# A change to a kernel

A Trainium2 kernel in raw Bass for eight cores. Each change is traced through the code before it is run; then its result is given, and at the end why.

## The inputs

From the reference program:

~~~python
D_MODEL = 2048
BATCH = 4
SEQ = 2048
DEPTH = 1
PLE_DIM = 256
EPS = 1e-6
NEG = -1e30
POOL_WIDTH = D_MODEL // 2
POOL_WINDOWS = (2, 4, 8, 16)
POOL_GROUPS = len(POOL_WINDOWS)
POOL_GROUP_DIM = POOL_WIDTH // POOL_GROUPS
HEAD_DIM = 128
N_HEADS = (D_MODEL // 2) // HEAD_DIM
N_KV_GROUPS = 2
HEADS_PER_GROUP = N_HEADS // N_KV_GROUPS
NSA_WIDTH = N_HEADS * HEAD_DIM
KV_WIDTH = N_KV_GROUPS * HEAD_DIM
N_BRANCH = 3
IN_WIDTH = POOL_WIDTH + NSA_WIDTH + 6 * KV_WIDTH + N_HEADS * N_BRANCH
ATTN_SCALE = HEAD_DIM ** -0.5
CMP_BLOCK = 32
CMP_STRIDE = 16
CMP_HIDDEN = 128
SEL_BLOCK = 64
N_SELECT = 16
SEL_QCHUNK = 32
WINDOW = 512
WIN_QBLOCK = 128
ROPE_THETA = 500000.0
ROPE_DIM = HEAD_DIM // 4
D_FF = -(-8 * D_MODEL // (3 * 256)) * 256
kernel_name = "hymba_pool_nsa_swiglu_ple"
def setup_inputs(seed: int = 0) -> dict:
    key = jax.random.key(seed)
    ks = jax.random.split(key, 24)
    f32 = jnp.float32
    L = DEPTH
    def nrm(k, shape, scale):
        return jax.random.normal(k, shape, f32) * scale
    def gain(k, shape):
        return 1.0 + 0.02 * jax.random.normal(k, shape, f32)
    return {
        'x': jax.random.normal(ks[0], (BATCH, SEQ, D_MODEL), f32),
        'p': jax.random.normal(ks[1], (DEPTH, BATCH, SEQ, PLE_DIM), f32),
        'in_norm_g': gain(ks[2], (L, D_MODEL)),
        'w_in': nrm(ks[3], (L, D_MODEL, IN_WIDTH), D_MODEL ** -0.5),
        'pool_w': nrm(ks[4], (L, POOL_GROUPS, POOL_GROUP_DIM, POOL_GROUP_DIM), POOL_GROUP_DIM ** -0.5),
        'pool_scale': gain(ks[5], (L, POOL_WIDTH)),
        'cmp_k_pe': nrm(ks[6], (L, CMP_BLOCK, HEAD_DIM), 0.02),
        'cmp_k_w1': nrm(ks[7], (L, CMP_BLOCK * HEAD_DIM, CMP_HIDDEN), (CMP_BLOCK * HEAD_DIM) ** -0.5),
        'cmp_k_w2': nrm(ks[8], (L, CMP_HIDDEN, HEAD_DIM), CMP_HIDDEN ** -0.5),
        'cmp_v_pe': nrm(ks[9], (L, CMP_BLOCK, HEAD_DIM), 0.02),
        'cmp_v_w1': nrm(ks[10], (L, CMP_BLOCK * HEAD_DIM, CMP_HIDDEN), (CMP_BLOCK * HEAD_DIM) ** -0.5),
        'cmp_v_w2': nrm(ks[11], (L, CMP_HIDDEN, HEAD_DIM), CMP_HIDDEN ** -0.5),
        'w_out': nrm(ks[12], (L, D_MODEL, D_MODEL), D_MODEL ** -0.5),
        'ffn_norm_g': gain(ks[13], (L, D_MODEL)),
        'w_gate': nrm(ks[14], (L, D_MODEL, D_FF), D_MODEL ** -0.5),
        'w_up': nrm(ks[15], (L, D_MODEL, D_FF), D_MODEL ** -0.5),
        'w_down': nrm(ks[16], (L, D_FF, D_MODEL), D_FF ** -0.5),
        'ple_norm_g': gain(ks[17], (L, D_MODEL)),
        'w_ple_gate': nrm(ks[18], (L, D_MODEL, D_MODEL), D_MODEL ** -0.5),
        'w_ple_proj': nrm(ks[19], (L, PLE_DIM, D_MODEL), PLE_DIM ** -0.5),
        'final_norm_g': gain(ks[20], (D_MODEL,)),
    }
~~~

## The kernel

This version passes the check below. Parts that the changes do not touch are left out, as marked.

~~~python
import numpy as np
from contextlib import ExitStack
import concourse.bass as bass
import concourse.mybir as mybir
from concourse.bass_utils import run_bass_kernel_spmd
F32 = mybir.dt.float32
BF16 = mybir.dt.bfloat16
AF = mybir.ActivationFunctionType
ALU = mybir.AluOpType
BIG = 1.0e30
SCALE = 128.0 ** -0.5
ARENA_BYTES = 212000
X_ORDER = [0, 1, 4, 6, 12, 2, 3, 5, 7, 13, 14, 15, 8, 9, 10, 11]
NQ_FF = [(0, 12), (12, 22), (22, 34), (34, 44)]
class Signal:
    def __init__(self, sem, counts, counted):
        self.sem = sem
        self.counts = counts
        self.counted = counted
        self.n = 0
    def up(self, point):
        self.n += 1
        self.counts[point] = self.n
        return self.sem, 1
    def landed(self, point):
        self.n += 16
        self.counts[point] = self.n
        return self.sem, 16
    def at(self, point):
        return self.sem, self.counts[point] if self.counted else 1
class Arena:
    def __init__(self, nc, nbytes):
        self.nbytes = nbytes
        self.t = nc.alloc_sbuf_tensor("arena", [128, nbytes // 4], F32)
# ... lines 35 to 51 left out
    def __init__(self, arena, start, end, name=""):
        self.a = arena
        self.p = start
        self.end = end
        self.name = name
    def take(self, shape, dtype=F32, parts=128):
        n = int(np.prod(shape)) * (2 if dtype == BF16 else 4)
        n = (n + 31) // 32 * 32
        off = self.p
        self.p += n
        assert self.p <= self.end, ("carver overflow", self.name, self.p, self.end)
        return self.a.view(off, shape, dtype, parts)
def plan_projection():
    plan = []
# ... lines 66 to 68 left out
    begun, moved = [], []
    def bank(group, b=None):
        if b is None:
            b = turn[0] % 5
            turn[0] += 1
        before = tenant.get(b)
        tenant[b] = group
        return b, before
    def outer(kind, lts, banks, dcs):
        plan.append(("mm", kind, tuple(lts), tuple(banks), tuple(dcs)))
    def ev_a(kind, lt, b):
        sl = None
        if kind != 1:
            sl = stages[0] % 2
            stages[0] += 1
        plan.append(("eva", kind, lt, b, sl, stages[0] - 1))
        return sl, stages[0] - 1
    def ev_b(kind, lt, sl, nth):
        if kind != 1:
            plan.append(("evb", kind, lt, sl, nth))
    def step(new=None):
        done = None
        if begun:
            kind, lt, b = begun.pop(0)
            done = (kind, lt) + ev_a(kind, lt, b)
        if moved:
            ev_b(*moved.pop(0))
        if done is not None:
            moved.append(done)
        if new is not None:
            begun.append(new)
    def proj(kind, lt, extra=()):
        b, before = bank((kind, lt))
        outer(kind, (lt,), ((b, before),), range(16))
        step((kind, lt, b))
        plan.extend(extra)
    t4 = (0, 1, 2, 3)
    b0 = [bank((0, lt), lt) for lt in t4]
    b1 = [bank((1, lt), 4 + lt) for lt in range(3)]
    for j in range(8):
        plan.append(("prep", 0, j))
        outer(0, t4, b0, (2 * j, 2 * j + 1))
        if j >= 4:
            outer(1, t4[0:3], b1, (2 * j - 8, 2 * j - 7))
        if j == 3:
            plan.append(("consts", 0))
    plan.append(("stat1", 0))
    outer(1, t4[0:3], b1, range(8, 16))
    e = [(0, lt) + ev_a(0, lt, lt) for lt in (0, 1)]
    for lt in range(3):
        ev_a(1, lt, 4 + lt)
    ev_b(*e[0])
    ev_b(*e[1])
    plan.append(("prep", 1, 0))
    e += [(0, lt) + ev_a(0, lt, lt) for lt in (2, 3)]
    outer(1, (3,), (bank((1, 3), 0),), range(16))
    ev_a(1, 3, 0)
    prepared = {(1, 0)}
    turn[0] = 1
    def prep(ch, j):
        if ch < 4 and (ch, j) not in prepared:
            prepared.add((ch, j))
            return [("prep", ch, j)]
        return []
    for ch in (1, 2, 3):
        lts = [4 * ch + i for i in range(4)]
        banks = [bank((0, lt)) for lt in lts]
        for j in range(8):
            plan.extend(prep(ch, j))
            if ch == 1 and j < 2:
                ev_b(*e[2 + j])
            outer(0, lts, banks, (2 * j, 2 * j + 1))
            if j == 0:
                step()
        if ch == 1:
            plan.append(("consts", 1))
        b = bank((1, lts[0]))
        outer(1, lts[0:1], (b,), range(0, 6))
        plan.append(("stat1", ch))
        begun.extend((0, lt, bb[0]) for lt, bb in zip(lts, banks))
        step()
        outer(1, lts[0:1], (b,), range(6, 16))
        step((1, lts[0], b[0]))
        plan.extend(prep(ch + 1, 0))
        spread = {2: ([("diag", 0)], [("bcast", 0), ("diag", 1)], [("bcast", 1)]),
                  3: ([("diag", 2)], [("bcast", 2), ("diag", 3)], [("bcast", 3)])}.get(ch, ([], [], []))
        proj(1, lts[1], spread[0])
        plan.extend(prep(ch + 1, 1))
        proj(1, lts[2], prep(ch + 1, 2) + spread[1])
        step()
        proj(1, lts[3], prep(ch + 1, 3) + spread[2])
# ... lines 160 to 163 left out
    for lt in range(16):
# ... lines 165 to 168 left out
        b, before = bank((5, i))
# ... lines 170 to 177 left out
FRATE = 80.0 / 150.0
AHEAD = 3
def plan_attention():
# ... lines 181 to 187 left out
        at = {}
# ... lines 189 to 204 left out
    for gi in range(4):
        for q in range(4):
            for cc in range(2):
                n = (gi * 4 + q) * 2 + cc
                fill += [("u0", n), ("u1", n)]
                if cc == 1 and waiting:
                    fill.append(("yp", waiting.pop(0)))
            waiting.append(gi * 4 + q)
    fill.append(("yp", waiting.pop(0)))
    plan = []
# ... lines 215 to 231 left out
    def on7(what):
        plan.append(what + (held7[0],))
        held7[0] = what
# ... lines 235 to 275 left out
    plan = []
    later = []
    count = {"n": 0, "sq": 0, "mid": 0, "norm": 0, "gu": 0, "dn": 0, "ss": 0, "gs": 0, "out": 0}
    def take(key):
        count[key] += 1
        return count[key] - 1
    def square(first):
        if first is None:
            return None
        return (take("sq"), "last" if first == "last" else "first" if first else take("mid"))
    def nsum(pc):
        return lambda: plan.append(("ns", take("norm"), pc))
    def nscale(pc, gi, out=False):
        def f():
            k = count["norm"] - 1
            base = None
            if out:
                base = count["out"]
                count["out"] += 16
            plan.append(("nb", k, pc))
            later.extend(("nx", k, pc, gi, m, base) for m in range(16))
        return f
    def flush():
        plan.extend(later)
        del later[:]
    def blocks(todo, hooks, rate=2):
        for i, f in enumerate(todo):
            f()
            plan.extend(later[:rate])
            del later[:rate]
            for h in hooks.get(i, ()):
                h()
    def o_block(q, mm, t):
        def f():
            m = X_ORDER[q * 4 + mm]
            plan.append(("o", take("n"), q, mm, m, t, square("last" if q == 3 and mm == 3 else q == 0 and mm == 0)))
        return f
# ... lines 313 to 318 left out
    def g_block(g, half, ci, t):
        def f():
            n = take("n")
            take("n")
            gu_last[g] = n
            plan.append(("g", n, g, half, ci, t, take("ss")))
        return f
    def load_gu(g):
        plan.append(("ldg", g, gu_last.get(g - 2)))
    def load_dn(fq, mq):
        k = take("dn")
        plan.append(("ldd", k, fq, mq, dn_last.get(k - 2)))
        return k
    def d_block(k, fq, mq, mm, t, sq):
        def f():
            n = take("n")
            dn_last[k] = n
            c0, c1 = NQ_FF[fq]
            plan.append(("d", n, k, mm, mq * 4 + mm, t, c1 - c0, square(sq(mq * 4 + mm))))
        return f
    for fq, (c0, c1) in enumerate(NQ_FF):
# ... lines 340 to 370 left out
    def f_block(q, mm, pc):
        def f():
            n = take("n")
            take("n")
            m = q * 4 + mm
            plan.append(("f", n, q, mm, m, pc, take("gs"), square("last" if m == 15 else m == 0)))
        return f
# ... lines 378 to 395 left out
NPG = 6
GRP = [(0, 3), (3, NPG), (NPG, 9), (9, 12), (12, 16)]
PIECES = {0: (0, 0, 512), 1: (1, 0, 512), 2: (1, 0, 256), 3: (1, 256, 512)}
NOT_ = 14
def emit(counts, counted):
    nc = bass.Bass("TRN2", target_bir_lowering=False)
    def din(name, shape):
        return nc.dram_tensor(name, list(shape), F32, kind="ExternalInput").ap()
# ... lines 404 to 433 left out
    out_d = nc.dram_tensor("out", [16, 128, 1024], F32, kind="ExternalOutput").ap()
    st = ExitStack()
    A = Arena(nc, ARENA_BYTES)
    ps = [st.enter_context(nc.psum_tensor(f"ps{i}", [128, 512], F32)) for i in range(8)]
    psb = [p[:].bitcast(BF16) for p in ps]
    def signal(name):
        return Signal(st.enter_context(nc.semaphore(name)), counts.setdefault(name, {}), counted)
    def flat(ap):
        return ap.rearrange("p a b -> p (a b)")
    CONST_END = 26624
    CC = Carver(A, 0, CONST_END, "const")
    tri = CC.take([3, 128], BF16)
    ident = tri[:, 0, :]
# ... lines 447 to 457 left out
    GF_OFF = CC.p
# ... lines 459 to 470 left out
    kcmpT = CC.take([2, 128], BF16)
    vcmp1 = CC.take([2, 164], BF16)
    PC = Carver(A, CONST_END, ARENA_BYTES, "persist")
    Q_OFF = PC.p
    qT = PC.take([2, 8, 4, 128], BF16)
    K_OFF = PC.p
    kall = PC.take([8, 2048], BF16)
    v1 = PC.take([4, 16, 132], BF16)
    YMIX_OFF = PC.p
# ... lines 480 to 484 left out
    SLOT = {"A": T0 + 65536, "B": YMIX_OFF + 16384, "C": Q_OFF}
    END0 = T0 + 65536 + 16384
    xs = [A.view(YMIX_OFF + 4096 * i, [2, 512]) for i in range(4)]
    TK = Carver(A, K_OFF, K_OFF + 16384, "prep")
    sqb = [TK.take([2, 512]) for _ in range(2)]
    acc2 = TK.take([2, 512])
    accF = TK.take([512])
    diag0 = TK.take([4, 128])
    EC = Carver(A, END0, ARENA_BYTES, "end")
    stage = [EC.take([4, 128], BF16) for _ in range(2)]
    rtmp = [EC.take([4, 32]) for _ in range(2)]
    rtmp2 = [EC.take([4, 32]) for _ in range(2)]
    GFC = Carver(A, GF_OFF, GF_OFF + 8192, "gfc")
    rstdB = GFC.take([8, 144])
    hid = GFC.take([3, 256])
    SMC = Carver(A, CC.p, CONST_END, "small")
# ... lines 501 to 505 left out
    kph = kall[:, 4:8].rearrange("p r (l n) -> p r l n", l=16)
# ... lines 507 to 510 left out
    AC = Carver(A, K_OFF + 16384, K_OFF + 32768, "attn")
# ... lines 512 to 516 left out
    PT = [A.view(END0 + 1024 * i, [4, 128], BF16) for i in range(4)]
    HID_OFF = GF_OFF + 4608
# ... lines 519 to 526 left out
    D_END = CONST_END + 65536
# ... lines 528 to 535 left out
    TMP = Carver(A, 768, 12288, "tmp")
    sq = [TMP.take([512]) for _ in range(2)]
    acc = [TMP.take([512]) for _ in range(2)]
    diagr = TMP.take([4, 128])
    sqL = flat(diagr)
    GF = Carver(A, GF_OFF, GF_OFF + 8192, "gf")
# ... lines 542 to 547 left out
    og = A.view(T0, [16, 256], F32)
# ... lines 549 to 563 left out
    l_dn = [signal(f"l_dn{i}") for i in range(2)]
    l_dx = signal("l_dx")
    l_pg = [l_wo[q] for q in range(4)]
    l_pp = [l_wU[q] for q in range(4)]
    d_out = [l_h[k] for k in range(14)]
    d_og = [l_h[14], l_h[15], l_cos, l_sin, l_selb]
    pe_grp, pe_tr, pe_st, pe_bc, pe_cb, pe_hid, pe_co = (signal("pe_" + n) for n in "grp tr st bc cb hid co".split())
    pe_s, pe_c1, pe_pv, pe_yt, pe_neg, pe_u, pe_yp = (signal("pe_" + n) for n in "s c1 pv yt neg u yp".split())
    pe_blk, pe_ns, pe_nb = (signal("pe_" + n) for n in "blk ns nb".split())
    a_sq, a_xg, a_ev, a_rt, a_bc, a_cb, a_hid, a_z, a_gate = (signal("a_" + n) for n in "sq xg ev rt bc cb hid z gate".split())
    a_exp, a_yp, a_sq2, a_ns, a_sg, a_gain, a_bcS = (signal("a_" + n) for n in "exp yp sq2 ns sg gain bcS".split())
    v_xg, v_acc, v_st, v_rsc, v_dg, v_rt, v_rope, v_ev, v_co = (signal("v_" + n) for n in "xg acc st rsc dg rt rope ev co".split())
    v_rs, v_o1, v_o2, v_c1, v_top, v_sel, v_neg, v_yt, v_u, v_fin = (signal("v_" + n) for n in "rs o1 o2 c1 top sel neg yt u fin".split())
    v_add, v_mul, v_nr, v_nd, v_nx, v_fm, v_og = (signal("v_" + n) for n in "add mul nr nd nx fm og".split())
    p_one, p_v1, p_cmp, p_y, p_gelu, p_neg, p_u, p_acc, p_og = (signal("p_" + n) for n in "one v1 cmp y gelu neg u acc og".split())
    P1 = plan_projection()
    P2, end_yt, nbank = plan_attention()
    P3 = plan_rest(end_yt)
    def sync(s):
        def load_x(n):
            s.dma_start(out=flat(xs[n % 4]), in_=xin_d[n]).then_inc(*l_xs[n % 4].landed(n))
        s.dma_start(out=flat(gcol), in_=gcol_d).then_inc(*l_gcol.landed(0))
        for n in range(4):
            load_x(n)
        for step in P1:
            if step[0] == "prep":
                n = step[1] * 8 + step[2]
                if n + 4 < 32:
# ... lines 592 to 603 left out
        def load_h(m):
            s.dma_start(out=flat(hres[m]), in_=xT_d[m]).then_inc(*l_h[m].landed("h"))
        score_of = {}
        value_of = {}
        for step in P2:
# ... lines 609 to 628 left out
        for step in P3:
# ... lines 630 to 641 left out
            elif step[0] == "tail":
                for gi, (m0, m1) in enumerate(GRP):
                    if m0 < NPG:
                        s.wait_ge(*p_og.at(m1 - 1))
                    else:
                        s.wait_ge(*v_og.at(m1 - 1))
                    s.dma_start(out=out_d[m0:m1, :, 768:1024].rearrange("m p t -> p m t"), in_=og[:, m0:m1]).then_inc(*d_og[gi].landed(("og", gi)))
        for n in range(18, 32):
            s.wait_ge(*d_out[n % NOT_].at(("o", n)))
        for gi in range(5):
            s.wait_ge(*d_og[gi].at(("og", gi)))
        s.nop()
    def gpsimd(p):
        p.memset(ones_f, 1.0).then_inc(*p_one.up(0))
        p.memset(nstt[:, 7, :], 1e-6).then_inc(*p_one.up(1))
        def load_w(slot, key):
            w, src = {"A": wA, "B": wB, "C": wC}[slot], wB_d[key]
            for u in range(4):
                p.dma_start(out=flat(w[:, 4 * u:4 * u + 4, :]), in_=src[:, 2048 * u:2048 * (u + 1)]).then_inc(*l_w[slot, u].landed(key))
        load_w("A", 0)
        p.dma_start(out=flat(tri), in_=c_tri_d).then_inc(*l_tri.landed(0))
        load_w("B", 1)
        p.memset(v1[:, :, :, 128:132], 1.0).then_inc(*p_v1.up(0))
        load_w("C", 2)
        for kv, (w1d, w2d, ped) in enumerate([(w1k_d, w2k_d, pek_d), (w1v_d, w2v_d, pev_d)]):
            p.dma_start(out=peT[kv], in_=ped).then_inc(*l_pe[kv].landed(0))
            if kv == 0:
                p.wait_ge(*a_xg.at(31))
                p.wait_ge(*v_xg.at(31))
            p.dma_start(out=flat(w1[kv]), in_=w1d).then_inc(*l_w1[kv].landed(0))
            p.dma_start(out=w2[kv], in_=w2d).then_inc(*l_w2[kv].landed(0))
        p.memset(vcmp1, 0.0).then_inc(*p_cmp.up("v"))
        p.memset(kcmpT, 0.0).then_inc(*p_cmp.up("k"))
        for g in range(2):
            p.wait_ge(*p_cmp.at("v"))
            p.dma_start(out=vcmp1[:, g, 129:161], in_=c_overlap_d).then_inc(*l_ovl[g].landed(0))
            p.wait_ge(*l_ovl[g].at(0))
            p.memset(vcmp1[0:127, g, 128:129], 1.0).then_inc(*p_cmp.up(("one", g)))
        p.wait_ge(*pe_grp.at((0, 15)))
        load_w("A", 3)
        p.wait_ge(*pe_grp.at((1, 15)))
        load_w("B", 4)
        p.dma_start(out=cvalid, in_=c_cvalid_d).then_inc(*l_cval.landed(0))
        p.dma_start(out=flat(Emat), in_=c_E_d).then_inc(*l_E.landed(0))
        for step in P1:
            if step[0] == "hid" and step[2] == 1:
                kv = step[1]
                p.wait_ge(*a_hid.at((kv, 1)))
                p.tensor_tensor(out=y_, in0=y_, in1=x_, op=ALU.mult).then_inc(*p_y.up((kv, 0)))
                p.wait_ge(*p_y.at((kv, 0)))
                p.tensor_tensor(out=y_, in0=y_, in1=x_, op=ALU.add).then_inc(*p_y.up((kv, 1)))
            elif step[0] == "gelu":
                kv = step[1]
                p.wait_ge(*a_z.at(kv))
                for g in range(2):
                    p.tensor_tensor(out=geluT[:, 2 * kv + g, 0:127], in0=z_[:, 127 * g:127 * g + 127], in1=x_[:, 127 * g:127 * g + 127], op=ALU.mult).then_inc(*p_gelu.up((kv, g)))
        p.wait_ge(*p_gelu.at((1, 1)))
        p.dma_start(out=flat(wgates), in_=wG_d).then_inc(*l_wg.landed(0))
        p.wait_ge(*pe_hid.at(1))
        p.dma_start(out=poolw.rearrange("p a b c -> p (a b c)"), in_=poolw_d).then_inc(*l_pw.landed(0))
        p.memset(negT.rearrange("p a b c -> p (a b c)"), 0.0).then_inc(*p_neg.up(0))
        def load_u(c):
            p.dma_start(out=flat(Uc[c % 4]), in_=wU_d[c]).then_inc(*l_wU[c % 4].landed(c))
# ... lines 705 to 707 left out
        for step in P2:
            if step[0] == "u1":
# ... lines 710 to 714 left out
                while sh < 2 << gi:
# ... lines 716 to 719 left out
                    else:
                        p.wait_ge(*p_u.at((n, k - 1)))
                    dst = sbuf2[k % 2]
                    p.tensor_tensor(out=dst[:, :, sh:144], in0=cur[:, :, sh:144], in1=cur[:, :, 0:144 - sh], op=ALU.add).then_inc(*p_u.up((n, k)))
                    cur = dst
                    sh *= 2
# ... lines 726 to 734 left out
        def load_gu(g):
            i = (g % 2) * 2
            p.dma_start(out=flat(wgu[i]), in_=wg_d[g]).then_inc(*l_gu[i].landed(g))
            p.dma_start(out=flat(wgu[i + 1]), in_=wu_d[g]).then_inc(*l_gu[i + 1].landed(g))
# ... lines 739 to 743 left out
        for step in P3:
            if step[0] in ("o", "d", "f"):
                how = step[-1]
                if how is not None and how[1] not in ("first", "last"):
# ... lines 748 to 752 left out
                    if added is not None:
                        p.wait_ge(*p_acc.at(added))
                    added = k
                    p.tensor_tensor(out=a_, in0=a_, in1=sq[k % 2][:, 0:c1 - c0], op=ALU.add).then_inc(*p_acc.up(k))
            elif step[0] == "ldg":
                g, blk = step[1:]
# ... lines 759 to 776 left out
            elif step[0] == "tail":
                p.wait_ge(*a_bcS.at(0))
                for m in range(NPG):
                    p.tensor_tensor(out=og[:, m], in0=hres[m][:, 1, 256:512], in1=bcS, op=ALU.mult).then_inc(*p_og.up(m))
    def scalar(a):
        def square_x(n):
            k = n % 2
            a.wait_ge(*l_xs[n % 4].at(n))
            if n % 8 == 0:
                if n:
                    a.wait_ge(*v_acc.at(("F", n // 8 - 1)))
                a.activation(out=acc2, in_=xs[n % 4], func=AF.Square).then_inc(*a_sq.up(n))
            else:
                if n > 2:
                    a.wait_ge(*v_acc.at(n - 2 if (n - 2) % 8 else n - 4))
                a.activation(out=sqb[k], in_=xs[n % 4], func=AF.Square).then_inc(*a_sq.up(n))
        for step in P1:
            if step[0] == "prep":
                _, ch, j = step
                n = ch * 8 + j
                d = 2 * j + 1
                square_x(n)
                if n == 0:
                    a.wait_ge(*l_gcol.at(0))
                a.activation(out=xg[:, d, ch * 512:(ch + 1) * 512], in_=xs[n % 4][:, 1, :], func=AF.Copy, scale=gcol[:, 3, d:d + 1]).then_inc(*a_xg.up(n))
            elif step[0] == "stat1":
                ch = step[1]
                a.wait_ge(*v_st.at(ch))
# ... lines 805 to 809 left out
            elif step[0] == "eva":
# ... lines 811 to 814 left out
                if kind == 1:
                    if lt == 0:
                        a.wait_ge(*p_v1.at(0))
                    a.activation(out=v1[:, :, lt, 0:128], in_=p4, func=AF.Copy, scale=rsc[:, lt:lt + 1]).then_inc(*a_ev.up((kind, lt)))
                else:
                    if nth >= 2:
                        a.wait_ge(*pe_tr.at(nth - 2))
                    a.activation(out=stage[sl], in_=p4, func=AF.Copy, scale=rsc[:, lt:lt + 1]).then_inc(*a_ev.up((kind, lt)))
            elif step[0] == "bias":
                kv = step[1]
                a.wait_ge(*pe_cb.at(kv))
                a.activation(out=cbias[:, kv, 0:1], in_=ps[7][:, 508 + kv:509 + kv], func=AF.Copy).then_inc(*a_cb.up(kv))
            elif step[0] == "hid" and step[2] == 1:
# ... lines 828 to 831 left out
                else:
                    a.wait_ge(*p_gelu.at((0, 1)))
                a.activation(out=x_, in_=ps[7][:, 0:254], func=AF.Identity, bias=cbias[:, kv, 0:1]).then_inc(*a_hid.up((kv, 0)))
                a.wait_ge(*a_hid.at((kv, 0)))
                a.activation(out=y_, in_=x_, func=AF.Square, scale=0.044715 ** 0.5).then_inc(*a_hid.up((kv, 1)))
            elif step[0] == "gelu":
                kv = step[1]
                a.wait_ge(*p_y.at((kv, 1)))
                a.activation(out=z_, in_=y_, func=AF.Sigmoid, scale=1.5957691216057308).then_inc(*a_z.up(kv))
            elif step[0] == "gate":
# ... lines 842 to 848 left out
        for step in P2:
# ... lines 850 to 876 left out
        def square(how, n, m, pc):
# ... lines 878 to 886 left out
            else:
                k = how[1]
                dst = sq[k % 2][:, 0:c1 - c0]
                if k >= 2:
                    a.wait_ge(*p_acc.at(k - 2))
            a.activation(out=dst, in_=h, func=AF.Square).then_inc(*a_sq2.up(how[0]))
        for step in P3:
# ... lines 894 to 927 left out
    def vector(v):
        for step in P1:
            if step[0] == "prep":
                _, ch, j = step
                n = ch * 8 + j
                d = 2 * j
                if n == 0:
                    v.wait_ge(*l_gcol.at(0))
                v.wait_ge(*l_xs[n % 4].at(n))
                v.tensor_scalar(out=xg[:, d, ch * 512:(ch + 1) * 512], in0=xs[n % 4][:, 0, :], scalar1=gcol[:, 3, d:d + 1], scalar2=None, op0=ALU.mult).then_inc(*v_xg.up(n))
                if j > 0:
                    v.wait_ge(*a_sq.at(n))
                    if j > 1:
                        v.wait_ge(*v_acc.at(n - 1))
                    v.tensor_tensor(out=acc2, in0=acc2, in1=sqb[n % 2], op=ALU.add).then_inc(*v_acc.up(n))
                if j == 7:
                    v.wait_ge(*v_acc.at(n))
                    v.tensor_tensor(out=accF, in0=acc2[:, 0, :], in1=acc2[:, 1, :], op=ALU.add).then_inc(*v_acc.up(("F", ch)))
            elif step[0] == "stat1":
                ch = step[1]
                v.wait_ge(*pe_st.at(ch))
                v.tensor_scalar(out=stt0[:, ch, 0:4], in0=ps[7][:, 0:4], scalar1=1.0 / 2048, scalar2=1e-6, op0=ALU.mult, op1=ALU.add).then_inc(*v_st.up(ch))
                v.wait_ge(*a_rt.at(ch))
                v.reciprocal(out=rsc[:, 4 * ch:4 * ch + 4], in_=stt0[:, ch, 4:8]).then_inc(*v_rsc.up(ch))
            elif step[0] == "diag":
                ch = step[1]
                if ch == 0:
# ... lines 955 to 960 left out
            elif step[0] == "eva" and step[1] != 1:
# ... lines 962 to 967 left out
                t1 = rtmp[sl][:, 0:nh]
                t2 = rtmp2[sl][:, 0:nh]
                r1 = rsc[:, lt:lt + 1]
                v.wait_ge(*a_ev.at((kind, lt)))
                if nth == 0:
                    v.wait_ge(*l_cos.at(0))
                    v.wait_ge(*l_sin.at(0))
                v.scalar_tensor_tensor(out=t1, in0=src[:, :, 0:32], scalar=r1, in1=c2, op0=ALU.mult, op1=ALU.mult).then_inc(*v_rt.up((nth, 0)))
                v.scalar_tensor_tensor(out=t2[:, :, 0:16], in0=src[:, :, 16:32], scalar=r1, in1=sA, op0=ALU.mult, op1=ALU.mult).then_inc(*v_rt.up((nth, 1)))
                v.scalar_tensor_tensor(out=t2[:, :, 16:32], in0=src[:, :, 0:16], scalar=r1, in1=sB, op0=ALU.mult, op1=ALU.mult).then_inc(*v_rt.up((nth, 2)))
                v.wait_ge(*v_rt.at((nth, 2)))
                v.tensor_tensor(out=stage[sl][:, 0:nh, 0:32], in0=t1, in1=t2, op=ALU.add).then_inc(*v_rope.up(nth))
            elif step[0] == "evb":
                _, kind, lt, sl, nth = step
                tb = 5 + sl
                pin = psb[tb][:, 0:512].rearrange("p (g t) -> p g t", g=4)
                v.wait_ge(*pe_tr.at(nth))
                if kind == 0:
                    v.tensor_copy(out=kph[:, :, :, 8 * lt:8 * lt + 8], in_=psb[tb][:, 0:512].rearrange("p (g n l) -> p g l n", g=4, l=16)).then_inc(*v_ev.up(nth))
                elif kind == 2:
                    v.tensor_copy(out=kall[:, 0:4, lt * 128:(lt + 1) * 128], in_=pin).then_inc(*v_ev.up(nth))
                else:
                    v.tensor_copy(out=qT[:, kind - 3, lt // 2], in_=pin).then_inc(*v_ev.up(nth))
            elif step[0] == "cout":
                g = step[1]
                v.wait_ge(*pe_co.at((g, 0)))
                if g == 0:
                    v.wait_ge(*p_cmp.at(("one", 1)))
                v.tensor_copy(out=kcmpT[:, g, 0:127], in_=ps[7][:, 0:127]).then_inc(*v_co.up((g, 0)))
                v.wait_ge(*pe_co.at((g, 1)))
                v.tensor_copy(out=vcmp1[0:127, g, 0:128], in_=ps[7][0:127, 128:256]).then_inc(*v_co.up((g, 1)))
            elif step[0] == "c1":
                importance_and_scale(v, 0)
            elif step[0] == "c1b":
                weigh_compressed(v, 0)
        for step in P2:
# ... lines 1004 to 1007 left out
            elif step[0] == "c2":
                oi = step[1]
                ii = oi % 2
                if oi == 4:
                    v.wait_ge(*l_selb.at(0))
                v.wait_ge(*v_c1.at(("imp", oi)))
                v.tensor_tensor(out=impb[ii], in0=impb[ii], in1=selbias[:, oi % 8, :], op=ALU.add).then_inc(*v_top.up((oi, 0)))
                v.wait_ge(*v_top.at((oi, 0)))
# ... lines 1016 to 1024 left out
            elif step[0] == "c3":
                oi = step[1]
                if oi == 4:
                    v.wait_ge(*p_neg.at(0))
                v.wait_ge(*pe_neg.at(oi))
                v.tensor_copy(out=negT[0:32, oi // 8, oi % 8 - 4], in_=psb[7][0:32, 512:640]).then_inc(*v_neg.up(oi))
            elif step[0] == "ev":
                oi, br = step[1:]
# ... lines 1033 to 1052 left out
            elif step[0] == "fin":
# ... lines 1054 to 1056 left out
                pl = pooled[(n // 2) % 2][:, cc, :]
                v.wait_ge(*p_u.at((n, gi)))
                if n >= 4:
                    v.wait_ge(*pe_yp.at(n // 2 - 2))
# ... lines 1061 to 1069 left out
        for step in P3:
# ... lines 1071 to 1115 left out
                    b = (base + m) % NOT_
                    if base + m >= NOT_:
                        v.wait_ge(*d_out[b].at(("o", base + m - NOT_)))
                    dst = outt[b][:, 0:c1 - c0]
                v.scalar_tensor_tensor(out=dst, in0=hres[m][:, t, c0:c1], scalar=gcol[:, gi, m:m + 1], in1=ps[7][:, 0:c1 - c0], op0=ALU.mult, op1=ALU.mult).then_inc(*v_nx.up((k, m)))
            elif step[0] == "tail":
                v.wait_ge(*a_bcS.at(0))
                for m in range(NPG, 16):
                    v.scalar_tensor_tensor(out=og[:, m], in0=hres[m][:, 1, 256:512], scalar=gcol[:, 2, m:m + 1], in1=ps[nb_last % 6][:, 0:256], op0=ALU.mult, op1=ALU.mult).then_inc(*v_og.up(m))
    def branch_scale(v, oi, br, dens):
        r_ = rs[scale_no[oi, br] % 2]
        s0 = (oi // 8) * 12 + br
        for i, (h0, h1, ap) in enumerate(dens):
            v.tensor_scalar(out=r_[:, 0, h0:h1], in0=ap, scalar1=1e-30, scalar2=None, op0=ALU.add).then_inc(*v_rs.up((oi, br, i)))
        v.wait_ge(*v_rs.at((oi, br, 1)))
        v.reciprocal(out=r_[:, 1, :], in_=r_[:, 0, :]).then_inc(*v_rs.up((oi, br, 2)))
        v.wait_ge(*v_rs.at((oi, br, 2)))
        if oi < 8 and br == 0:
            v.wait_ge(*a_gate.at(oi))
        v.tensor_tensor(out=r_[:, 2, :], in0=r_[:, 1, :], in1=gsig[:, oi % 8, s0:s0 + 10:3], op=ALU.mult).then_inc(*v_rs.up((oi, br, 3)))
        v.wait_ge(*v_rs.at((oi, br, 3)))
        return r_
    def cmp_at(oi, r):
        if oi == 0:
            return (7, 340) if r == 3 else (6, 161 * r)
        return 4 + r // 2, 161 * (r % 2)
    def importance_and_scale(v, oi):
# ... lines 1143 to 1148 left out
        if oi % 8 >= 4:
            ib = impb[oi % 2]
            for n, r in enumerate((2, 3, 0, 1)):
                b, c0 = cmp_at(oi, r)
                if n == 0:
                    v.tensor_scalar(out=ib, in0=ps[b][:, c0 + 129:c0 + 161], scalar1=r_[:, 1, r:r + 1], scalar2=None, op0=ALU.mult).then_inc(*v_c1.up(("i", oi, n)))
                else:
                    v.wait_ge(*v_c1.at(("i", oi, n - 1)))
                    v.scalar_tensor_tensor(out=ib, in0=ps[b][:, c0 + 129:c0 + 161], scalar=r_[:, 1, r:r + 1], in1=ib, op0=ALU.mult, op1=ALU.add).then_inc(*v_c1.up(("i", oi, n) if n < 3 else ("imp", oi)))
    def weigh_compressed(v, oi):
        r_ = rs[scale_no[oi, 0] % 2]
        for r in (2, 3, 0, 1):
            b, c0 = cmp_at(oi, r)
            v.tensor_scalar(out=oaccs[oi % 3][:, r, :], in0=ps[b][:, c0:c0 + 128], scalar1=r_[:, 2, r:r + 1], scalar2=None, op0=ALU.mult).then_inc(*v_c1.up((oi, r)))
    def transposed(v, oi):
        g, ot = oi // 8, oi % 8
        v.wait_ge(*pe_yt.at(oi))
        v.tensor_copy(out=ymixT[:, 8 + g * 4:12 + g * 4, ot * 128:(ot + 1) * 128], in_=psb[7][:, 0:512].rearrange("p (r t) -> p r t", r=4)).then_inc(*v_yt.up(oi))
    end_of = {(step[2], step[3]): step[1] for step in P2 if step[0] == "B" and step[5] == step[6] - 1}
    scale_no = {(0, 0): 0}
    for step in P2:
        if step[0] in ("c1", "ev"):
# ... lines 1171 to 1174 left out
    for i, step in enumerate(P3):
        if step[0] in ("o", "d", "f"):
# ... lines 1177 to 1180 left out
    def tensor(t):
        ready = set()
        scored7 = None
        def bank_left(before):
            if before is None:
                return
            if before[0] == 1:
                t.wait_ge(*a_ev.at(before))
            elif before[0] == 5:
                t.wait_ge(*a_gate.at(before[1]))
            else:
                t.wait_ge(*v_rope.at(rope_no[before]))
        for step in P1:
# ... lines 1194 to 1213 left out
            elif step[0] == "stat1":
                ch = step[1]
                t.wait_ge(*v_acc.at(("F", ch)))
                if ch == 0:
                    t.wait_ge(*p_one.at(0))
                else:
                    t.wait_ge(*v_st.at(ch - 1))
# ... lines 1221 to 1229 left out
                if ch:
                    t.wait_ge(*a_bc.at(ch - 1))
                t.matmul(ps[7][:, 0:288].rearrange("p (a b) -> p a b", a=2), lhsT=ones_f, rhs=flat(diag0).rearrange("p (a b) -> p a b", a=2)[:, :, 112:256],
                         start=True, stop=True).then_inc(*pe_bc.up(ch))
            elif step[0] == "evb":
                _, kind, lt, sl, nth = step
                t.wait_ge(*v_rope.at(nth))
                if nth == 0:
                    t.wait_ge(*l_tri.at(0))
                if nth < 2:
                    t.wait_ge(*a_ev.at((1, 1 + nth)))
                else:
                    t.wait_ge(*v_ev.at(nth - 2))
                if sl == 1 and ("c1b", 0) in ready:
                    t.wait_ge(*v_c1.at((0, 1)))
                for r in range(4):
                    mm = t.transpose(out=psb[5 + sl][:, r * 128:(r + 1) * 128], in_=stage[sl][:, r, :], identity=ident)
                mm.then_inc(*pe_tr.up(nth))
            elif step[0] == "bias":
                kv = step[1]
                t.wait_ge(*l_w1[kv].at(0))
                t.wait_ge(*l_pe[kv].at(0))
                if kv == 0:
                    t.wait_ge(*a_bc.at(3))
                else:
                    t.wait_ge(*a_cb.at(0))
# ... lines 1256 to 1258 left out
            elif step[0] == "hid":
                _, kv, half = step
                o = ps[7][:, 0:254].rearrange("p (g n) -> p g n", g=2)
                if kv == 0 and half == 0:
                    t.wait_ge(*a_cb.at(1))
                    t.wait_ge(*v_ev.at(15))
                elif half == 0:
                    t.wait_ge(*a_hid.at((0, 0)))
# ... lines 1267 to 1270 left out
            elif step[0] == "cout":
                g = step[1]
                if g == 0:
                    t.wait_ge(*l_w2[0].at(0))
                    t.wait_ge(*l_w2[1].at(0))
                    t.wait_ge(*p_gelu.at((1, 1)))
                    t.wait_ge(*a_hid.at((1, 0)))
                else:
# ... lines 1279 to 1291 left out
            elif step[0] == "c0":
                t.wait_ge(*v_co.at((1, 1)))
                t.wait_ge(*l_cval.at(0))
                t.wait_ge(*v_ev.at(copy_no[3, 1]))
                compressed_scores(t, 0, 7).then_inc(*pe_s.up(("c", 0)))
            elif step[0] == "c1":
                t.wait_ge(*a_exp.at(("c", 0)))
                t.wait_ge(*l_ovl[0].at(0))
                t.wait_ge(*l_ovl[1].at(0))
                t.wait_ge(*v_ev.at(copied6))
                compressed_values(t, 0)
            elif step[0] == "c1b":
                ready.add(("c1b", 0))
        def bank_free(k):
            if k >= 2:
                t.wait_ge(*a_exp.at(k - 2))
            else:
                bank_left(last_in[k])
        def left6(before):
            if before[0] == "u":
                t.wait_ge(*v_u.at(before[1]))
            elif before[0] == "yp":
                t.wait_ge(*a_yp.at((before[1], 1)))
            else:
                t.wait_ge(*v_c1.at((0, 1)))
                t.wait_ge(*v_ev.at(copied_all))
        def left7(before):
            if before[0] == "yt":
                t.wait_ge(*v_yt.at(before[1]))
            elif before[0] == "c3":
                t.wait_ge(*v_neg.at(before[1]))
            else:
                t.wait_ge(*v_c1.at((0, 3)))
        def transposes(oi):
            t.wait_ge(*v_o2.at((oi, 3)))
            for r in range(4):
                mm = t.transpose(out=psb[7][:, r * 128:(r + 1) * 128], in_=obf[oi % 2][:, r, :], identity=ident)
            mm.then_inc(*pe_yt.up(oi))
        for step in P2:
# ... lines 1331 to 1334 left out
            elif step[0] == "c1":
# ... lines 1336 to 1339 left out
                else:
                    t.wait_ge(*v_ev.at(copied_all))
                    bank_left(last_in[4])
                compressed_values(t, oi)
            elif step[0] == "c3":
                oi, before = step[1:]
                left7(before)
                t.wait_ge(*v_sel.at(oi))
                t.transpose(out=psb[7][0:32, 512:640], in_=selbf[oi % 2], identity=ident).then_inc(*pe_neg.up(oi))
            elif step[0] == "A":
                _, i, k, oi, br, kt, si, nst = step
# ... lines 1351 to 1355 left out
                if i == 0:
                    t.wait_ge(*v_ev.at(copied_all))
                    t.wait_ge(*a_ev.at((1, 15)))
                if chosen and si == 1:
                    t.wait_ge(*v_neg.at(oi))
# ... lines 1361 to 1369 left out
            elif step[0] == "B":
# ... lines 1371 to 1379 left out
                elif si == 0:
                    if oi < 15:
                        t.wait_ge(*v_c1.at((oi + 1, 1)))
                    else:
                        t.wait_ge(*v_o2.at((14, 3)))
# ... lines 1385 to 1434 left out
        for step in P3:
# ... lines 1436 to 1511 left out
            elif step[0] == "ns":
                _, k, pc = step
                tt, c0, c1 = PIECES[pc]
                nj = (c1 - c0) // 128
                t.wait_ge(*p_acc.at(summed[k][1]))
                t.wait_ge(*a_sq2.at(summed[k][0]))
                if k:
# ... lines 1519 to 1536 left out
    def compressed_scores(t, oi, b):
        g, ot = oi // 8, oi % 8
        t.matmul(ps[b][:], lhsT=kcmpT[:, g, :], rhs=qT[:, g, ot].rearrange("p r t -> p (r t)"), start=True, stop=False)
        m = cvalid[:, ot * 128:(ot + 1) * 128]
        return t.matmul(ps[b][:].rearrange("p (r t) -> p r t", r=4), lhsT=ident, rhs=m.unsqueeze(1).to_broadcast([128, 4, 128]), start=False, stop=True)
    def compressed_values(t, oi):
        for r in range(4):
            b, c0 = cmp_at(oi, r)
            t.matmul(ps[b][:, c0:c0 + 161], lhsT=PTc[oi % 2][:, r, :], rhs=vcmp1[:, oi // 8, 0:161], start=(r in ((0, 3) if oi == 0 else (0, 2))), stop=True, skip_group_check=True).then_inc(*pe_c1.up((oi, r)))
    rope_no = {(step[1], step[2]): step[5] for step in P1 if step[0] == "eva"}
    copy_no = {(step[1], step[2]): step[4] for step in P1 if step[0] == "evb"}
    copied_all = max(copy_no.values())
    last_in = {}
    copied6 = None
    for step in P1:
        if step[0] == "mm":
            for lt, (b, before) in zip(step[2], step[3]):
                last_in[b] = (step[1], lt)
        elif step[0] == "gate":
            last_in[step[2]] = (5, step[1])
        elif step[0] == "evb" and step[3] == 1 and ("c1", 0) not in last_in:
            copied6 = step[4]
        elif step[0] == "c1":
            last_in["c1", 0] = copied6
    exp_of = {step[1]: step[2] for step in P2 if step[0] == "A"}
    exp_no = {step[1]: step[2] for step in P2 if step[0] == "c0"}
    hidden = {}
    summed = {}
    ss = None
    order = {}
    for step in P3:
        if step[0] == "g":
            ss = step[6]
        elif step[0] == "d":
            hidden[step[2]] = ss
        if step[0] in ("o", "d", "f") and step[-1] is not None:
            pc = step[5]
            how = step[-1]
# ... lines 1575 to 1590 left out
def build():
    counts = {}
    emit(counts, False)
    return emit(counts, True)
def _tile_cols(W, c0, n):
    return np.ascontiguousarray(W[:, c0:c0 + n].reshape(16, 128, n).transpose(1, 0, 2).reshape(128, 16 * n))
def _consts(th):
    f32 = np.float32
    off = 128 * (1 - th)
    L = np.arange(2048)
# ... lines 1601 to 1606 left out
    def tokmaj(a):
        w = a.shape[1]
        return np.ascontiguousarray(a.reshape(16, 128, w).transpose(1, 0, 2).reshape(128, 16 * w))
# ... lines 1610 to 1622 left out
    E = np.zeros((128, 16, 128), f32)
    for kt in range(16):
        E[2 * kt + k // 64, kt, k] = 30000.0
    ident = np.eye(128, dtype=f32)
# ... lines 1627 to 1640 left out
def _own_local():
    return np.concatenate([np.arange(256 * i + 128, 256 * i + 256) for i in range(8)])
def _tile_wide(W):
    return np.ascontiguousarray(W.reshape(16, 128, 512).transpose(1, 0, 2).reshape(128, 16 * 512))
# ... lines 1645 to 1666 left out
    for fq, (c0, c1) in enumerate(NQ_FF):
# ... lines 1668 to 1692 left out
_NC_CACHE = {}
# ... lines 1694 to 1710 left out
~~~

## The check

Each version is built for the chip and then run in the instruction-level simulator with its race detector on. The run must end, and the outputs must be finite and agree with the reference within bounds. A version can fail by a data race, a semaphore race, a deadlock, NaN or inf, wrong values, a read of memory that it has not written, or a refusal by the build. The simulator fills memory that was never written with NaN and refuses most reads of bytes that still belong to an earlier tile. The race detector takes semaphore waits and drains, with what follows from them, as order. Queue order serves between TensorE's matmuls and transposes, except in the row-tile case below; on another engine it does not order a compute instruction's write after an earlier compute instruction's read, whatever the distance. It also counts as data races, when nothing orders them, two engines on one PSUM bank and 32-partition quadrant, reads included; two matmuls from different row tiles of one tiling mode into one bank and quadrant; and two Pool instructions in which different Q7 cores both read or both write the same 16 partitions, the cores being counted from each operand's start partition. A wait on an engine's compute instruction covers its earlier compute instructions. Most reads of SBUF or PSUM bytes last written under another tensor's name are refused, padding included.

## Change 1, to the kernel above

~~~diff
--- before.py
+++ after.py
@@ -103,45 +103,75 @@
         step((kind, lt, b))
         plan.extend(extra)
     t4 = (0, 1, 2, 3)
+    q1, q2, q3, q4 = (tuple(range(4 * i, 4 * i + 4)) for i in range(4))
     b0 = [bank((0, lt), lt) for lt in t4]
-    b1 = [bank((1, lt), 4 + lt) for lt in range(3)]
     for j in range(8):
         plan.append(("prep", 0, j))
         outer(0, t4, b0, (2 * j, 2 * j + 1))
-        if j >= 4:
-            outer(1, t4[0:3], b1, (2 * j - 8, 2 * j - 7))
         if j == 3:
             plan.append(("consts", 0))
     plan.append(("stat1", 0))
-    outer(1, t4[0:3], b1, range(8, 16))
     e = [(0, lt) + ev_a(0, lt, lt) for lt in (0, 1)]
-    for lt in range(3):
-        ev_a(1, lt, 4 + lt)
+    b4, b5, b6, b7 = (bank((0, 4 + i), b) for i, b in enumerate((4, 6, 0, 1)))
+    plan.append(("prep", 1, 0))
+    outer(0, (4, 5), (b4, b5), (0, 1))
     ev_b(*e[0])
+    e.append((0, 2) + ev_a(0, 2, 2))
+    plan.append(("prep", 1, 1))
+    outer(0, (4, 5), (b4, b5), (2, 3))
     ev_b(*e[1])
-    plan.append(("prep", 1, 0))
-    e += [(0, lt) + ev_a(0, lt, lt) for lt in (2, 3)]
-    outer(1, (3,), (bank((1, 3), 0),), range(16))
-    ev_a(1, 3, 0)
-    prepared = {(1, 0)}
+    e.append((0, 3) + ev_a(0, 3, 3))
+    outer(0, (6,), (b6,), (0, 1, 2, 3))
+    plan.append(("prep", 1, 2))
+    ev_b(*e[2])
+    outer(0, (7,), (b7,), (0, 1, 2, 3))
+    outer(0, (4, 5, 6, 7), (b4, b5, b6, b7), (4, 5))
+    ev_b(*e[3])
+    for j in range(3, 8):
+        plan.append(("prep", 1, j))
+        outer(0, (4, 5, 6, 7), (b4, b5, b6, b7), (2 * j, 2 * j + 1))
+    plan.append(("consts", 1))
+    v0, v1_ = bank((1, 0), 2), bank((1, 1), 3)
+    outer(1, (0, 1), (v0, v1_), q1)
+    plan.append(("stat1", 1))
+    outer(1, (0, 1), (v0, v1_), q2)
+    e = [(0, lt) + ev_a(0, lt, b) for lt, b in ((4, 4), (5, 6))]
+    plan.append(("prep", 2, 0))
+    v2 = bank((1, 2), 4)
+    outer(1, (2,), (v2,), q1 + q2)
+    ev_b(*e[0])
+    e.append((0, 6) + ev_a(0, 6, 0))
+    v3 = bank((1, 3), 6)
+    outer(1, (3,), (v3,), q1 + q2)
+    ev_b(*e[1])
+    e.append((0, 7) + ev_a(0, 7, 1))
+    v4 = bank((1, 4), 0)
+    outer(1, (4,), (v4,), q1 + q2)
+    ev_b(*e[2])
+    outer(1, (0, 1, 2, 3, 4), (v0, v1_, v2, v3, v4), q3)
+    ev_b(*e[3])
+    plan.append(("prep", 2, 1))
+    outer(1, (0, 1, 2, 3, 4), (v0, v1_, v2, v3, v4), q4)
+    for lt, b in ((0, 2), (1, 3), (2, 4), (3, 6), (4, 0)):
+        ev_a(1, lt, b)
+    prepared = {(1, j) for j in range(8)} | {(2, 0), (2, 1)}
     turn[0] = 1
     def prep(ch, j):
         if ch < 4 and (ch, j) not in prepared:
             prepared.add((ch, j))
             return [("prep", ch, j)]
         return []
-    for ch in (1, 2, 3):
+    proj(1, 5, prep(2, 2))
+    proj(1, 6, prep(2, 3))
+    proj(1, 7)
+    for ch in (2, 3):
         lts = [4 * ch + i for i in range(4)]
         banks = [bank((0, lt)) for lt in lts]
         for j in range(8):
             plan.extend(prep(ch, j))
-            if ch == 1 and j < 2:
-                ev_b(*e[2 + j])
             outer(0, lts, banks, (2 * j, 2 * j + 1))
             if j == 0:
                 step()
-        if ch == 1:
-            plan.append(("consts", 1))
         b = bank((1, lts[0]))
         outer(1, lts[0:1], (b,), range(0, 6))
         plan.append(("stat1", ch))
@@ -575,7 +605,7 @@
     v_xg, v_acc, v_st, v_rsc, v_dg, v_rt, v_rope, v_ev, v_co = (signal("v_" + n) for n in "xg acc st rsc dg rt rope ev co".split())
     v_rs, v_o1, v_o2, v_c1, v_top, v_sel, v_neg, v_yt, v_u, v_fin = (signal("v_" + n) for n in "rs o1 o2 c1 top sel neg yt u fin".split())
     v_add, v_mul, v_nr, v_nd, v_nx, v_fm, v_og = (signal("v_" + n) for n in "add mul nr nd nx fm og".split())
-    p_one, p_v1, p_cmp, p_y, p_gelu, p_neg, p_u, p_acc, p_og = (signal("p_" + n) for n in "one v1 cmp y gelu neg u acc og".split())
+    p_sum, p_one, p_v1, p_cmp, p_y, p_gelu, p_neg, p_u, p_acc, p_og = (signal("p_" + n) for n in "sum one v1 cmp y gelu neg u acc og".split())
     P1 = plan_projection()
     P2, end_yt, nbank = plan_attention()
     P3 = plan_rest(end_yt)
@@ -660,9 +690,22 @@
                 p.dma_start(out=flat(w[:, 4 * u:4 * u + 4, :]), in_=src[:, 2048 * u:2048 * (u + 1)]).then_inc(*l_w[slot, u].landed(key))
         load_w("A", 0)
         p.dma_start(out=flat(tri), in_=c_tri_d).then_inc(*l_tri.landed(0))
-        load_w("B", 1)
         p.memset(v1[:, :, :, 128:132], 1.0).then_inc(*p_v1.up(0))
-        load_w("C", 2)
+        p.memset(vcmp1, 0.0).then_inc(*p_cmp.up("v"))
+        p.memset(kcmpT, 0.0).then_inc(*p_cmp.up("k"))
+        for step in P1:
+            if step[0] == "prep":
+                _, ch, j = step
+                n = ch * 8 + j
+                if j > 0:
+                    p.wait_ge(*a_sq.at(n))
+                    if j > 1:
+                        p.wait_ge(*p_sum.at(n - 1))
+                    p.tensor_tensor(out=acc2[:, 1, :], in0=acc2[:, 1, :], in1=sqb[n % 2][:, 1, :], op=ALU.add).then_inc(*p_sum.up(n))
+                if n == 13:
+                    load_w("B", 1)
+                elif n == 23:
+                    load_w("C", 2)
         for kv, (w1d, w2d, ped) in enumerate([(w1k_d, w2k_d, pek_d), (w1v_d, w2v_d, pev_d)]):
             p.dma_start(out=peT[kv], in_=ped).then_inc(*l_pe[kv].landed(0))
             if kv == 0:
@@ -670,8 +713,6 @@
                 p.wait_ge(*v_xg.at(31))
             p.dma_start(out=flat(w1[kv]), in_=w1d).then_inc(*l_w1[kv].landed(0))
             p.dma_start(out=w2[kv], in_=w2d).then_inc(*l_w2[kv].landed(0))
-        p.memset(vcmp1, 0.0).then_inc(*p_cmp.up("v"))
-        p.memset(kcmpT, 0.0).then_inc(*p_cmp.up("k"))
         for g in range(2):
             p.wait_ge(*p_cmp.at("v"))
             p.dma_start(out=vcmp1[:, g, 129:161], in_=c_overlap_d).then_inc(*l_ovl[g].landed(0))
@@ -789,6 +830,7 @@
             else:
                 if n > 2:
                     a.wait_ge(*v_acc.at(n - 2 if (n - 2) % 8 else n - 4))
+                    a.wait_ge(*p_sum.at(n - 2 if (n - 2) % 8 else n - 4))
                 a.activation(out=sqb[k], in_=xs[n % 4], func=AF.Square).then_inc(*a_sq.up(n))
         for step in P1:
             if step[0] == "prep":
@@ -939,9 +981,10 @@
                     v.wait_ge(*a_sq.at(n))
                     if j > 1:
                         v.wait_ge(*v_acc.at(n - 1))
-                    v.tensor_tensor(out=acc2, in0=acc2, in1=sqb[n % 2], op=ALU.add).then_inc(*v_acc.up(n))
+                    v.tensor_tensor(out=acc2[:, 0, :], in0=acc2[:, 0, :], in1=sqb[n % 2][:, 0, :], op=ALU.add).then_inc(*v_acc.up(n))
                 if j == 7:
                     v.wait_ge(*v_acc.at(n))
+                    v.wait_ge(*p_sum.at(n))
                     v.tensor_tensor(out=accF, in0=acc2[:, 0, :], in1=acc2[:, 1, :], op=ALU.add).then_inc(*v_acc.up(("F", ch)))
             elif step[0] == "stat1":
                 ch = step[1]
@@ -979,11 +1022,11 @@
                 v.tensor_tensor(out=stage[sl][:, 0:nh, 0:32], in0=t1, in1=t2, op=ALU.add).then_inc(*v_rope.up(nth))
             elif step[0] == "evb":
                 _, kind, lt, sl, nth = step
-                tb = 5 + sl
-                pin = psb[tb][:, 0:512].rearrange("p (g t) -> p g t", g=4)
+                turned = psb[turned_in(nth)][:, 0:512]
+                pin = turned.rearrange("p (g t) -> p g t", g=4)
                 v.wait_ge(*pe_tr.at(nth))
                 if kind == 0:
-                    v.tensor_copy(out=kph[:, :, :, 8 * lt:8 * lt + 8], in_=psb[tb][:, 0:512].rearrange("p (g n l) -> p g l n", g=4, l=16)).then_inc(*v_ev.up(nth))
+                    v.tensor_copy(out=kph[:, :, :, 8 * lt:8 * lt + 8], in_=turned.rearrange("p (g n l) -> p g l n", g=4, l=16)).then_inc(*v_ev.up(nth))
                 elif kind == 2:
                     v.tensor_copy(out=kall[:, 0:4, lt * 128:(lt + 1) * 128], in_=pin).then_inc(*v_ev.up(nth))
                 else:
@@ -1122,6 +1165,8 @@
                 v.wait_ge(*a_bcS.at(0))
                 for m in range(NPG, 16):
                     v.scalar_tensor_tensor(out=og[:, m], in0=hres[m][:, 1, 256:512], scalar=gcol[:, 2, m:m + 1], in1=ps[nb_last % 6][:, 0:256], op0=ALU.mult, op1=ALU.mult).then_inc(*v_og.up(m))
+    def turned_in(nth):
+        return 5 if nth < 8 else 5 + nth % 2
     def branch_scale(v, oi, br, dens):
         r_ = rs[scale_no[oi, br] % 2]
         s0 = (oi // 8) * 12 + br
@@ -1236,14 +1281,16 @@
                 t.wait_ge(*v_rope.at(nth))
                 if nth == 0:
                     t.wait_ge(*l_tri.at(0))
-                if nth < 2:
-                    t.wait_ge(*a_ev.at((1, 1 + nth)))
-                else:
+                if nth == 9:
+                    t.wait_ge(*a_ev.at((1, 3)))
+                elif nth >= 10:
                     t.wait_ge(*v_ev.at(nth - 2))
-                if sl == 1 and ("c1b", 0) in ready:
-                    t.wait_ge(*v_c1.at((0, 1)))
+                    if nth % 2 and ("c1b", 0) in ready:
+                        t.wait_ge(*v_c1.at((0, 1)))
+                elif nth:
+                    t.wait_ge(*v_ev.at(nth - 1))
                 for r in range(4):
-                    mm = t.transpose(out=psb[5 + sl][:, r * 128:(r + 1) * 128], in_=stage[sl][:, r, :], identity=ident)
+                    mm = t.transpose(out=psb[turned_in(nth)][:, r * 128:(r + 1) * 128], in_=stage[sl][:, r, :], identity=ident)
                 mm.then_inc(*pe_tr.up(nth))
             elif step[0] == "bias":
                 kv = step[1]
@@ -1554,10 +1601,10 @@
                 last_in[b] = (step[1], lt)
         elif step[0] == "gate":
             last_in[step[2]] = (5, step[1])
-        elif step[0] == "evb" and step[3] == 1 and ("c1", 0) not in last_in:
+        elif step[0] == "evb" and step[3] == 1 and "c1" not in last_in:
             copied6 = step[4]
         elif step[0] == "c1":
-            last_in["c1", 0] = copied6
+            last_in["c1"] = copied6
     exp_of = {step[1]: step[2] for step in P2 if step[0] == "A"}
     exp_no = {step[1]: step[2] for step in P2 if step[0] == "c0"}
     hidden = {}
~~~

### Trace

1. The hunks in order, with no judgement.
   - `plan_projection`: kind 1 leaves banks 4-6 during chunk 0. Chunk 1 now puts kind 0 in banks 4, 6, 0, 1, and V tiles 0-4 in banks 2, 3, 4, 6, 0. `proj(1, 5..7)` follows, and the loop covers chunks 2 and 3 only.
   - Signals: new `p_sum`.
   - `gpsimd`: the `vcmp1`/`kcmpT` memsets move early. A prep loop adds the second half of `acc2`. `load_w("B", 1)` moves to n = 13 and `load_w("C", 2)` to n = 23.
   - `scalar`: an extra `p_sum` wait before `sqb` is rewritten.
   - `vector`: the add covers half 0 only, and a `p_sum` wait stands before `accF`. `evb` reads bank `turned_in(nth)`.
   - `tensor`: transposes write `turned_in(nth)` with new waits.
   - `last_in` key: `("c1", 0)` becomes `"c1"`.

2. Does `acc2` stay ordered with Pool as a third party? ACT writes all of it at n = 0. Pool at n = 1 waits `a_sq.at(1)`, which covers n = 0. At n = 2..7 it waits `a_sq.at(n)` and `p_sum.at(n - 1)`, so its in-place chain is ordered by semaphore. DVE owns half 0. At n = 7 DVE runs `v.wait_ge(*p_sum.at(n))`, value 7, and then reads both halves. ACT at n = 8 overwrites after `v_acc.at(("F", 0))`, so Pool's seventh add is also behind it. Pool at n = 9 waits `a_sq.at(9)`. The last chunk ends with `p_sum` = 28 at n = 31, and every `at(n - 1)` index has j >= 1, so each key exists.

3. Can ACT overwrite `sqb` while Pool reads it? At n = 3 it waits `p_sum.at(1)`. At n = 10, n-2 = 8 is a multiple of 8, so the wait is on 6, the last user of `sqb[0]` because n = 8 went to `acc2`. At n = 9 it is 7 and at n = 31 it is 29. The parity is right in each case. Later, kind 2 copies by DVE overwrite this region through `kall[:, 0:4]`. DVE has already waited `p_sum.at(31)` for its `("F", 3)`, which closes Pool's last read.

4. Are the Pool operands legal? `acc2[:, 1, :]` and `sqb[n % 2][:, 1, :]` are SBUF fp32, 128 partitions from partition 0, so each core keeps its own 16 partitions. PSUM is not touched.

5. Do the Pool moves starve anyone? `load_w("B", 1)` needs only `a_sq.at(13)`, and the first kind 1 matmul is planned after prep (1,7). ACT's path to n = 13 needs kind 0 matmuls, whose weights A are issued first. `load_w("C", 2)` at n = 23 precedes kind 2, which the visible plan places after chunk 3. The `w1` loads waited on `a_xg.at(31)` before too. `p_cmp` still counts "v" then "k" then the ones, so `at("v")` = 1 holds. The memset targets are carved for themselves in `CC`; part of the layout there is left out.

6. The bank tenants are run by hand. Banks 0-3 hold (0,0..3).
   - (0,4) in bank 4 and (0,5) in bank 6 have no tenant.
   - (0,6) in bank 0 waits `v_rope` 0, and (0,7) in bank 1 waits `v_rope` 1.
   - V0 in bank 2 and V1 in bank 3 wait `v_rope` 2 and 3.
   - V2, V3 and V4 in banks 4, 6 and 0 wait `v_rope` 4, 5 and 6.

   `v_rope` covers ACT's read as well, since DVE waits `a_ev` first. `turn` restarts at 1: `proj(1,5)` takes bank 1 behind (0,7), then banks 2 and 3 behind (1,0) and (1,1). Chunk 2 starts at turn 4: bank 4 behind (1,2), 0 behind (1,4), 1 behind (1,5), 2 behind (1,6). The evacuations of (1,5) and (1,6) come from the steps in `proj(1,6)` and `proj(1,7)`, before that. Bank 3 for (1,8) follows (1,7), evacuated at j = 0. The old turn at chunk 2 was 9, the same bank 4, so later banks are unchanged.

7. Can the transposes collide in bank 5? For nth 0..8 the bank is 5. nth = 0 meets no earlier tenant, and 1..8 wait `v_ev.at(nth - 1)`, 8 through `elif nth:`. nth = 9 goes to bank 6, whose last tenant (1,3) is read by ACT, and waits `a_ev.at((1, 3))`. nth = 10 waits `v_ev` 8 and 11 waits `v_ev` 9, which match banks 5 and 6. The Trainium skill makes bank and quadrant the unit of collision, and these waits serialise PE with both readers. For nth >= 8, `nth % 2` equals `sl`, so the `c1b` wait keeps its meaning.

8. Stage slots: nth 4 to 7 alternate 0, 1, 0, 1. ACT's (0,6) waits `pe_tr.at(4)`, and `ev_b(*e[0])` is planned before it; (0,7) waits `pe_tr.at(5)`, also before it. The same holds for nth 2 and 3 in chunk 0. Since `a_ev` sits behind `pe_tr`, the `rtmp` reuse is ordered too.

9. Is there a cycle across queues? DVE runs eva 0, eva 1, prep (1,0), evb 0. PE runs the (4,5) matmuls on d 0-1, then transpose 0, needing prep (1,0) and `v_rope` 0, both earlier on DVE. Matmul (0,6) on d 0-3 needs prep (1,1), planned before it; the (4,5) matmuls already used d 2-3. In chunk 1, V2 in bank 4 needs eva 4, which needs `stat1` 1; PE issued that before V2. DVE then holds at evb 4 until PE passes V2, which needs nothing later. Each wait points backwards in plan order, so none closes a circle.

10. Is `accF` safe? Prep (1,7) comes after `stat1` 0 in DVE order, and that step waits `pe_st.at(0)`. Prep (2,7) likewise follows `stat1` 1. For `rsc`, eva (0,4) precedes every kind 1 tile of chunk 1; the exact wait is left out.

11. `mm` emission (start flags, `l_w` waits, `xg` waits) is left out. Mixed tiles 0-4 use chunks whose kind 0 work is already issued, and dc order per tile stays ascending: 0-7, then 8-11, then 12-15. `last_in[5]` no longer exists; visible users read only `last_in[k]` for k < 2 and `last_in[4]`. The renamed key has no visible reader besides its own test. The one new semaphore is small against the 256 on the core, of which some are reserved.

12. Weighing: no fault was followed to failure. The riskiest new access is the nth = 9 transpose into bank 6, where V tile (1,3) sat, closed by `t.wait_ge(*a_ev.at((1, 3)))`. Next is Pool's read of `sqb`, closed by the added `p_sum` wait on ACT. What risk remains lies in the unseen `mm` lines. The forecast is a pass.

Verdict before the run: it passes the check (chance of passing: 83 in 100).

### Result

The version passed the check. It also gave the right result on a Trainium2 chip.

## Why change 1 passed

A near version failed with a data race:

~~~text
PsumBankConflict: PSUM bank conflict (core 0): DVE READ(ps5) and the earlier PE WRITE(ps5) both use PSUM bank 5, partitions 0-31, and nothing orders them: the earlier instruction is PE instruction #92 and engine DVE is only synchronized with PE instructions through #84.
Prior Instruction I-1133 :  PE Matmult out=[dt.bfloat16@ps5_set+384:[[1024, 128], [1, 128]]] in=[dt.bfloat16@arena_set:[[106000, 128], [1, 128]], dt.bfloat16@arena_set+104320:[[106000, 128], [1, 128]]] start_tensor_calc=True stop_tensor_calc=True is_transpose=True tile_size=(128, 128) tile_position=(0, 0)  update:S[pe_tr]++1
[cut]
~~~

From that version to this one (the hunks that bear on the fault; 4 others are left out):

~~~diff
--- before.py
+++ after.py
@@ -1023,5 +1023,5 @@
             elif step[0] == "evb":
                 _, kind, lt, sl, nth = step
-                turned = psb[5][:, 512 * sl:512 * sl + 512]
+                turned = psb[turned_in(nth)][:, 0:512]
                 pin = turned.rearrange("p (g t) -> p g t", g=4)
                 v.wait_ge(*pe_tr.at(nth))
@@ -1166,4 +1166,6 @@
                 for m in range(NPG, 16):
                     v.scalar_tensor_tensor(out=og[:, m], in0=hres[m][:, 1, 256:512], scalar=gcol[:, 2, m:m + 1], in1=ps[nb_last % 6][:, 0:256], op0=ALU.mult, op1=ALU.mult).then_inc(*v_og.up(m))
+    def turned_in(nth):
+        return 5 if nth < 8 else 5 + nth % 2
     def branch_scale(v, oi, br, dens):
         r_ = rs[scale_no[oi, br] % 2]
@@ -1280,8 +1282,14 @@
                 if nth == 0:
                     t.wait_ge(*l_tri.at(0))
-                if nth >= 2:
+                if nth == 9:
+                    t.wait_ge(*a_ev.at((1, 3)))
+                elif nth >= 10:
                     t.wait_ge(*v_ev.at(nth - 2))
+                    if nth % 2 and ("c1b", 0) in ready:
+                        t.wait_ge(*v_c1.at((0, 1)))
+                elif nth:
+                    t.wait_ge(*v_ev.at(nth - 1))
                 for r in range(4):
-                    mm = t.transpose(out=psb[5][:, (4 * sl + r) * 128:(4 * sl + r + 1) * 128], in_=stage[sl][:, r, :], identity=ident)
+                    mm = t.transpose(out=psb[turned_in(nth)][:, r * 128:(r + 1) * 128], in_=stage[sl][:, r, :], identity=ident)
                 mm.then_inc(*pe_tr.up(nth))
             elif step[0] == "bias":
~~~

The narrow place is bank 5 of PSUM, through which nth 0 to 8 all pass. `turned_in` sends nth 0 to 7 there and the even nth after them. `t.wait_ge(*v_ev.at(nth - 1))` holds nth 1 to 8 until DVE has read the previous transposes.

The near version put every `evb` transpose in `psb[5]`, split into halves by `sl`, and for the bank waited only on `v_ev.at(nth - 2)`. That protects a half, but not the bank. PE could write one half while DVE still read the other. The message names a DVE read of ps5 against PE #92, written at element 384 with `update:S[pe_tr]++1`; DVE was synchronized with PE only through #84.

In the near code element 384 is r = 3 of `sl` 0. The pair is likely nth 2 written while nth 1 is read: `outer(0, (6,), (b6,), (0, 1, 2, 3))` gives four matmuls and nth 2 gives four transposes, eight instructions after #84.

The deciding rule is in the check's description and the message: two engines in one bank and 32-partition quadrant need an order, reads included. The Trainium skill's PSUM page says the same of the chip, where such a collision raises an error and mostly corrupts reads.

From nth 9 the banks alternate, so between transposes `v_ev.at(nth - 2)` suffices from nth 10 (odd nth after `c1b` also wait on `v_c1.at((0, 1))`), and `a_ev.at((1, 3))` clears bank 6 for nth 9.

The trace in hindsight. The forecast was right. Step 7 decided it: it follows bank 5 through nth 0 to 8, quotes `v_ev.at(nth - 1)`, and checks nth 9 and the alternation after it. `p_sum` does reach 28, the `sqb` waits at n = 9, 10 and 31 fall on 7, 6 and 29, and the turn at chunk 2 was 9 and is 4, both giving bank 4.

Step 12 puts nth = 9 first as the risk. The near run failed earlier, inside bank 5, a place that step 7 had already closed.

Steps 10 and 11 rest partly on left-out lines: the `rsc` wait and the `mm` emission. The passes in the simulator and on the chip settle those doubts for this version.

To carry over. When double-buffered transposes are packed into the halves of one PSUM bank, check that each PE write waits for the reader of the previous transpose in that bank and quadrant, not only for the reader of the same half.
